# A change to a kernel

A Trainium2 kernel in raw Bass. Each change is traced through the code before it is run; then its result is given, and at the end why.

## The inputs

From the reference program:

~~~python
D_MODEL = 1024
BATCH = 1
SEQ = 1024
DEPTH = 1
CHUNK = 64
HEAD_DIM = 64
N_BRANCH = 4
BRANCH_WIDTH = D_MODEL // N_BRANCH
CONV_WIDTH = 3
SC_WIDTH = BRANCH_WIDTH
SB_HEADS = BRANCH_WIDTH // HEAD_DIM
SB_WIDTH = SB_HEADS * HEAD_DIM
SB_BLOCK = 128
RW_HEADS = BRANCH_WIDTH // HEAD_DIM
RW_WIDTH = RW_HEADS * HEAD_DIM
RW_DECAY_LORA = 64
RW_A_LORA = 64
RW_GATE_LORA = 128
RW_GN_EPS = 64e-5
RW_DECAY_SCALE = math.exp(-0.5)
SG_GROUPS = 4
SG_WIDTH = BRANCH_WIDTH
SG_GROUP_WIDTH = SG_WIDTH // SG_GROUPS
SG_CHUNK = 128
D_FF = ((8 * D_MODEL // 3 + 127) // 128) * 128
RMS_EPS = 1e-6
LN_EPS = 1e-5
SC_OFF = 0
SB_OFF = SC_OFF + 3 * SC_WIDTH
RW_OFF = SB_OFF + 3 * SB_WIDTH
RW_COLS = 3 * RW_WIDTH + RW_DECAY_LORA + RW_A_LORA + RW_GATE_LORA
SG_OFF = RW_OFF + RW_COLS
GATE_OFF = SG_OFF + 2 * SG_WIDTH
IN_COLS = GATE_OFF + N_BRANCH * D_MODEL
D_MIX = D_MODEL
A_HEAD_DIM = 64
A_HEADS = (D_MIX // 2) // A_HEAD_DIM
A_WIDTH = A_HEADS * A_HEAD_DIM
BLOCK = 128
B_HEADS = 8
def setup_inputs(seed=0):
    out = dict(first_inputs(seed))
    for name, value in second_inputs(seed + 1).items():
        if name != "x":
            out[name + "_2"] = value
    return out
def setup_inputs(seed=0):
    import zlib
    import numpy as np
    out = dict(_drawn_inputs(seed))
    spreads = {}
    factors = {'gate_b': 3.707,
     'rw_w2': 4.082,
     'rw_a0': 7.69,
     'rw_k_k': 8.0,
     'rw_k_a': 6.841,
     'rw_gn_g': 7.526,
     'rw_gn_b': 8.0,
     'sg_ln_g': 8.0,
     'sg_ln_b': 8.0,
     'sg_b': 6.434,
     'ffn_norm_g': 2.807,
     'rel_bias_2': 8.0,
     'norm_gain_2': 6.438,
     'a_q_gain_2': 8.0,
     'a_k_gain_2': 8.0,
     'q_c_gain_2': 8.0,
     'kv_c_gain_2': 8.0,
     'qn_gain_2': 8.0,
     'qr_gain_2': 8.0,
     'kn_gain_2': 8.0,
     'kr_gain_2': 8.0}
    for name, (base, spread) in spreads.items():
        noise = np.random.default_rng([zlib.crc32(name.encode()), seed]).standard_normal(out[name].shape)
        drawn = base * np.exp(spread * noise) if base else spread * noise
        out[name] = jnp.asarray(drawn.astype(out[name].dtype))
    for name, factor in factors.items():
        out[name] = (out[name] * factor).astype(out[name].dtype)
    return out
~~~

## The kernel

This version passes the check below. Parts that the changes do not touch are left out, as marked.

~~~python
import itertools
import math
from contextlib import ExitStack
import numpy as np
import concourse.bass as bass
from concourse import mybir
P = 128
T = 1024
D = 1024
KT = D // P
HALF = 512
NB = T // P
BW = 256
BT = BW // P
C = 64
# ... lines 16 to 117 left out
SEMS = (
    "w_split", "prm_clear", "prm_in", "rel_in", "par_in", "h_ready", "x_out", "gate_ready",
    "y_split", "p_ready", "bias_rows", "bias_out", "at_s", "q_split", "kv_split", "pos_in",
    "at_pt_copied0", "at_pt_copied1", "out_taken", "consts", "wsg_copied", "wsg_ready", "masks", "rk_m", "rk_p", "rk_lv",
# ... lines 122 to 129 left out
    "g_split", "h_split", "bias_p", "n2_sq", "n2_ss", "n2_q", "at_z", "at_o_taken", "at_o",
    "at_p", "at_pt", "at_root", "at_half_gated", "rot", "sines",
# ... lines 132 to 148 left out
def hybrid_layers(nc, x, mix_norm_g, w_in, gate_b, sc_conv_w, sc_out, sb_out, rw_mu, rw_w0, rw_w2,
# ... lines 150 to 158 left out
    with ExitStack() as ctx:
# ... lines 160 to 269 left out
        gated = [at(f"gated{z}", [P, T], F32, H0 + o * K) for z, o in enumerate((52, 32))]
# ... lines 271 to 341 left out
        gp = ctx.enter_context(nc.psum_tensor("gp", [P, 2, T], F32))
# ... lines 343 to 410 left out
            return (sum_0, sum_1, sum_2)[e][:, :]
        def x_scale(e):
            return (up_scale, in_scale, fin_scale)[e][:, :]
        def slot(p):
            if P_FFN <= p < P_IN2 and p % 4 >= 2:
                return sm[:, 2 * (p % 2):2 * (p % 2) + 2, :].rearrange("p a b -> p (a b)")
            if P_BR <= p < P_BR + EARLY:
                return sm[:, 2:4, :].rearrange("p a b -> p (a b)")
            return gp[:, p % 2, :]
        def gate_place(d, n):
            return gate_first if n == 0 and d < 2 else gate_in[n]
        def state_place(ch):
            u = ch // 2 % 4
            return sm[:, ch % 2, :].rearrange("p (f u c) -> p f u c", f=2, u=4)[:, :, u, :]
        def up_bank(p, i):
            return bank((0 if p % 2 else 4) + PRODUCT_BANK[i])
        def up_view(p, m):
            pair = sm[:, 2 * m:2 * m + 2, :].rearrange("p a b -> p (a b)")
            return pair if p % 2 else gp[:, m, :]
        def w_slot(n):
            r = n % WRING
            if r >= 4:
                return [w[:, :] for w in w_more[r - 4]]
            c = slice(HALF * (r % 2), HALF * (r % 2) + HALF)
            return w_hi[:, r // 2, c], w_lo[:, r // 2, c]
        def w_quad(n):
            p, i = divmod(n, 7)
            raw = up_raw[p % 2]
            return (raw[:, 0, 0:HALF], w_sum[0][:, :], w_sum[1][:, :], raw[:, 1, 0:HALF], raw[:, 0, HALF:1024],
                    raw[:, 1, HALF:1024], w_sum[1][:, :])[i]
        def down_tiles(c):
            return 4 if c < 5 else 2
        def slot_frees(p):
            return frees_before(p - 2 if P_FFN + 2 <= p < P_IN2 else p)
        def bank(b):
            if b < 4:
                return sm[:, b, :]
            return gp[:, (b - 4) // 2, HALF * (b % 2):HALF * (b % 2) + HALF]
        PAIRS = 2 * NB
        def sb_chunks(m):
            before = sum(n // 4 + 1 for n in range(m))
            return [(c, before + c) for c in range(m // 4 + 1)]
        def sb_blocks(m, c):
            return [2 * k + hh for k in range(2 * c, min(2 * c + 2, m // 2 + 1)) for hh in range(2)]
        def sb_pieces(step):
            starts = [(m, step - SB_START[m]) for m in range(PAIRS)]
            turns = [(m, step - SB_START[m + 1]) for m in range(PAIRS)]
            return ([(m, c - 1) for m, c in turns if 1 <= c <= m // 4 + 1],
                    [(m, c) for m, c in turns if 0 <= c <= m // 4],
                    [(m, c) for m, c in starts if 0 <= c <= m // 8])
        def sb_scores_through(m, c):
            return sum(2 * (n // 8 + 1) for n in range(m)) + 2 * (c + 1)
        def at_unit(u):
            return u // 8 % 4, BLOCK_ORDER[u % 8]
        def at_place(u):
            return u % 4 if u < UNITS else (0, 3, 2, 1)[u % 4]
        def at_chunks(u):
            before = sum(BLOCK_ORDER[n] // 2 + 1 for n in range(u % 8))
            first = PAIR_CHUNKS * (u // 8) + before
            return [(c, first + c) for c in range(at_unit(u)[1] // 2 + 1)]
        def at_blocks(u, c):
            return [2 * k + hh for k in range(2 * c, min(2 * c + 2, at_unit(u)[1] + 1)) for hh in range(2)]
        def in_tile(n):
            return (c_q[:, n, :] if n < 2 else c_kv[:, :] if n == 2 else k_rope[:, :] if n == 3
# ... lines 475 to 484 stand in the diff
        @block.sync
        def _(sp):
            wait = Waits(sp, None)
            def load_weights(t):
                if t >= 2:
                    sp.wait_ge(s["w_split"], t - 1)
                for dst, src in weight_dmas(t):
                    sp.dma_start(dst, src).then_inc(s[f"w_loaded{t % 2}"], 16)
            sp.dma_start(mix_row[:, :], mix_norm_g[0].rearrange("(t p) -> t p", p=P)).then_inc(s["x_in0"], 16)
            for tt in range(NB):
                sp.dma_start(x_tok[:, tt, :], x[0, P * tt:P * tt + P, :]).then_inc(x_landed(tt), 16)
            load_weights(0)
            wait("prm_clear")
            rows = [("gate_b", gate_b[0]), ("sc_w", sc_conv_w[0]),
                    ("mu", rw_mu[0]), ("w0", rw_w0[0]), ("a0", rw_a0[0]), ("k_k", rw_k_k[0]),
                    ("k_a", rw_k_a[0]), ("r_k", rw_r_k[0]), ("gn_g", rw_gn_g[0]), ("gn_b", rw_gn_b[0]), ("ffn_g", ffn_norm_g[0]),
                    ("fin_g", final_norm_g), ("g2", norm_gain_2[0]), ("q_c", q_c_gain_2[0]),
                    ("kv_c", kv_c_gain_2[0])]
            for name, a in rows:
                if name == "sc_w":
                    src = a.rearrange("w (t p) -> (w t) p", p=P)
                elif name == "r_k":
                    src = a.rearrange("(t h) p -> t (h p)", h=2)
                else:
                    src = a.rearrange("(t p) -> t p", p=P)
                r = ROWS[name]
                sp.dma_start(prm[r:r + src.shape[0], 0, :], src).then_inc(s["prm_in"], 16)
            for name, a in (("a_q", a_q_gain_2[0]), ("a_k", a_k_gain_2[0]), ("qn", qn_gain_2[0]), ("kn", kn_gain_2[0]),
                            ("qr", qr_gain_2[0]), ("kr", kr_gain_2[0])):
                r, n = ROWS[name], P // a.shape[0]
                sp.dma_start(prm[r:r + 1, 0, :].rearrange("o (n p) -> o n p", n=n),
                             a.rearrange("(o n p) -> o n p", o=1, n=1).to_broadcast([1, n, P // n])) \
                    .then_inc(s["prm_in"], 16)
            sp.dma_start(rel_rows[0:32, :], rel_bias_2).then_inc(s["rel_in"], 16)
            sp.dma_start(buckets[:, :], bucket_table).then_inc(s["rel_in"], 16)
            sp.dma_start(freq[:, :], rope_freq).then_inc(s["par_in"], 16)
            taps = ffn_conv_w[0].rearrange("w (t p) -> (w t) p", p=P)
            sp.dma_start(prm[:, 1, :], taps[0:P]).then_inc(s["prm_in"], 16)
            sp.dma_start(prm[0:4, 2, :], taps[P:P + 4]).then_inc(s["prm_in"], 16)
            for n, a in enumerate((sg_ln_g[0], sg_ln_b[0])):
                sp.dma_start(row_g[:, n, :], a.partition_broadcast(P)).then_inc(s["par_in"], 16)
            sp.dma_start(lora[0:64, 0, :], rw_w2[0]).then_inc(s["par_in"], 16)
            sp.dma_start(lora[64:128, 0, :], rw_a2[0]).then_inc(s["par_in"], 16)
            sp.dma_start(lora[:, 1, :], rw_g2[0]).then_inc(s["par_in"], 16)
            sp.dma_start(sg_bias[:, :], sg_b[0]).then_inc(s["par_in"], 16)
            sp.dma_start(sg_w_raw[:, :, :], sg_w[0].rearrange("g t s -> t g s")).then_inc(s["par_in"], 16)
            load_weights(1)
            wait("x_turned", 2 * NB)
            sp.dma_start(x_spill, x_t[:, :, :]).then_inc(s["x_out"], 16)
            for t in range(2, T_GATE + 2):
                load_weights(t)
                if t == 4:
                    wait("bias_rows")
                    sp.dma_start(bias_spill, bias_vec[:, :]).then_inc(s["bias_out"], 16)
            for g in range(32):
                load_weights(T_GATE + 2 + g)
                sp.wait_ge(s["gate_ready"], g + 1)
                sp.dma_start(gates_spill[g], gate_out[:, g % 2, :]).then_inc(s[f"gate_stored{g % 2}"], 16)
            for t in range(T_RW + 2, T_BR + 2):
                load_weights(t)
            for z in range(2):
                sp.wait_ge(s[f"gate_stored{z}"], 16 * 16)
            def load_gate(d, n):
                if d:
# ... lines 549 to 682 left out
        def _(pool):
# ... lines 684 to 755 left out
            for g in range(32):
                split_weights(T_GATE + 1 + g)
                for step in (2 * g, 2 * g + 1):
                    for m, c in sb_pieces(step)[2]:
# ... lines 760 to 771 left out
            def rk_levels(ft):
                pool.wait_ge(s["rk_m"], ft + 1)
                for n in range(1, 6):
# ... lines 775 to 783 left out
                    pool.tensor_tensor(m_lv[n % 2][:, :, :, :].rearrange("p h u c -> p (h u) c"),
                                       m_t[:, :, :, :].rearrange("p h u c -> p (h u) c"),
                                       masks[:, 3 + n, :].unsqueeze(1).to_broadcast([P, NCH, C]),
# ... lines 787 to 789 left out
            for ft in range(2):
                ends = small[:, 32 + 16 * ft:48 + 16 * ft].rearrange("p (u q) -> p q u", q=2)
                for q in range(2):
                    ins = pool.tensor_tensor(s_step[ft][:, q], masks[:, 0, :].unsqueeze(1).to_broadcast([P, NB, C]),
                                             ends[:, q].unsqueeze(2).to_broadcast([P, NB, C]), ALU.mult)
# ... lines 795 to 800 left out
            for q, (d, n) in enumerate(MERGE_ORDER):
# ... lines 802 to 816 left out
                pool.tensor_tensor(merged[:, d % 2, :], merged[:, d % 2, :], gated[q % 2][:, :], ALU.add) \
# ... lines 818 to 824 left out
            turn = rope_turn[:, :].rearrange("p (b h c) -> p b h c", b=4, h=2)
            select(turn[:, :, 1, :], [[-32, 4], [-1, 16]], 0, 1, ALU.not_equal, 1.0)
            select(turn[:, :, 0, :], [[-32, 4], [-1, 16]], -16, 1, ALU.not_equal, -1.0)
# ... lines 828 to 895 left out
            for j in range(4):
                pool.wait_ge(s["at_o_taken"], UNITS + NB * (j + 1))
# ... lines 898 to 902 left out
        def _(pe):
# ... lines 904 to 948 left out
            for i in range(2 * NB):
# ... lines 950 to 954 left out
                for k in range(4):
                    mm = pe.transpose(bank(4 + i % 4)[:, P * k:P * k + P],
# ... lines 957 to 1063 left out
            for g in range(32):
# ... lines 1065 to 1067 left out
                for half in range(2):
# ... lines 1069 to 1072 left out
                    outputs, turns, scores = sb_pieces(2 * g + half)
# ... lines 1074 to 1077 left out
                    for m, c in scores:
# ... lines 1079 to 1121 left out
            def rk_products(ft, o, lhs, rhs):
                for u in range(NB):
                    for q in range(2):
                        for hh in range(2):
                            c = slice(P * u + C * q, P * u + C * q + C)
                            mm = pe.matmul(bank(o + hh)[part(q), C * u:C * u + C], lhs[part(hh), c], rhs[part(hh), c],
# ... lines 1128 to 1147 left out
            def rk_turn(n):
# ... lines 1149 to 1155 left out
                for tt in range(NB):
                    mm = pe.transpose(gp[:, 1, P * tt:P * tt + P], src[:, P * tt:P * tt + P], ident[:, :])
                mm.then_inc(s["rk_tok_t"], 1)
            def rk_post(kind, ft, z):
                for u in range(NB):
                    for hh in range(2):
                        for q in range(2):
                            tokens = gp[part(q), z, HALF * hh + C * u:HALF * hh + C * u + C]
                            states = gp[part(hh), z, HALF * q + C * u:HALF * q + C * u + C]
                            o, l, r = {
# ... lines 1166 to 1168 left out
                                "step": (states, xa[ft][part(q), hh, u, :], b_tok[ft][part(q), u, part(hh)]),
# ... lines 1170 to 1173 left out
            def rk_post_0(place):
# ... lines 1175 to 1183 left out
                elif place == 3:
                    pe.wait_ge(s["rk_post0"], 2)
                    rk_post("step", 0, 1)
# ... lines 1187 to 1193 left out
            def rk_rounds(ft, beside):
                pe.wait_ge(s["rk_mats_taken"], 5 * ft + 3)
                for n in range(1, 6):
                    z = 5 * ft + n - 1
                    pe.wait_ge(s["rk_lv"], z + 1)
                    for hh in range(2):
                        if n > 1:
                            pe.wait_ge(s["rk_x_added"], 2 * z - 1 + hh)
                        for u in range(NB):
                            for q in range(2):
                                mm = pe.matmul(bank(hh)[part(q), C * u:C * u + C], m_lv[n % 2][part(q), hh, u, :],
# ... lines 1205 to 1207 left out
                    for hh in range(2):
# ... lines 1209 to 1211 left out
                        for u in range(NB):
                            c = slice(C * u, C * u + C)
                            if n < 5:
                                for q in range(2):
                                    pe.matmul(bank(2 + hh)[part(q), c], inv_t[ft][part(q), hh, u, :],
                                              m_p[part(q), hh, u, :], start=True, stop=True, skip_group_check=True)
                            for q in range(2):
                                mm = pe.matmul(bank(4 + hh)[part(q), c], m_p[part(q), hh, u, :],
# ... lines 1220 to 1244 left out
            def rk_local(ch):
# ... lines 1246 to 1257 left out
                for ft in range(2):
                    for hh in range(2):
                        o = gp[part(hh), ft, HALF * q + C * u:HALF * q + C * u + C]
# ... lines 1261 to 1284 left out
            rk_post("step", 1, 1)
# ... lines 1286 to 1291 left out
            for ch in range(1, NCH):
# ... lines 1293 to 1302 left out
                for ft in range(2):
                    for hh in range(2):
                        mm = pe.matmul(gp[part(hh), ft, HALF * q + C * u:HALF * q + C * u + C], s_all[part(hh), ch, ft, :],
# ... lines 1306 to 1377 left out
                        hi, lo = g_tile[c % 2][k]
                        for half in range(2):
                            cols = slice(HALF * half, HALF * half + HALF)
                            o = slot(p)[:, cols]
                            pe.matmul(o, wh, hi[:, cols], start=(k == 0), stop=False)
                            pe.matmul(o, wh, lo[:, cols], start=False, stop=False)
                            mm = pe.matmul(o, wl, hi[:, cols], start=False, stop=(k == n - 1))
                    mm.then_inc(s["p_ready"], 1)
            def turn_rope(view, place):
                for half in range(2):
                    c = slice(HALF * half, HALF * half + HALF)
                    mm = pe.matmul(sm[:, place + half, :], rope_turn[:, :], view[:, c], start=True, stop=True)
                mm.then_inc(s["rot"], 1)
            wait("quads")
            for n in range(24):
                if n == 0:
                    follow(T_IN2, P_IN2, h_hi, h_lo, "h_split", 1)
                    for z in range(2):
                        pe.wait_ge(s[f"p_free{z}"], frees_before(P_IN2 + z))
                    x_sums(1)
                else:
                    whole(T_IN2 + n, P_IN2 + n, h_hi, h_lo)
                if n == 5:
                    x_sums(2)
                i = n - 1
                if 0 <= i < 12:
                    pe.wait_ge(s["n2_sq"], i + 1)
                    if i >= 2:
                        pe.wait_ge(s["n2_rt"], i - 1)
                    which = ones if i < 3 else quad_ones if i == 3 else head_ones
                    for half in range(2):
                        mm = pe.matmul(sm[:, half, :], which[:, :], nsq[:, HALF * half:HALF * half + HALF],
                                       start=(i != 1), stop=(i != 0), skip_group_check=True)
                    mm.then_inc(s["n2_ss"], 1)
                elif 12 <= i < 16:
                    p = P_IN2 + i
                    pe.wait_ge(s[f"p_free{p % 2}"], frees_before(p) + 1)
                    if i == 12:
                        pe.wait_ge(s["root"], 3)
                    else:
                        pe.wait_ge(s["v_taken"], 8 + i - 12)
                    for tt in range(NB):
                        mm = pe.transpose(sm[:, 2 + tt // 4, P * (tt % 4):P * (tt % 4) + P],
                                          vt_2[:, i - 12, P * tt:P * tt + P], ident[:, :])
                    mm.then_inc(s["v_turned"], 1)
                elif i == 16:
                    pe.wait_ge(s["n2_rt"], 11)
                    pe.wait_ge(s["n2_q"], 3)
                    turn_rope(k_rope, 0)
            pe.wait_ge(s["v_taken"], 12)
            pe.wait_ge(s["rot_used"], 1)
            pe.wait_ge(s["n2_q"], 11)
            def attention(units, scores, s_buf, pt_buf, v, evicted):
                def z(u):
                    if u >= 1:
                        pe.wait_ge(s["at_s"], 2 * u)
                    scores(*at_unit(u))
                def turn(u):
                    pe.wait_ge(s["at_p"], 2 * (u + 1))
                    for c, r in at_chunks(u):
                        if r >= 3:
                            pe.wait_ge(s[f"at_pt_copied{(r - 3) % 2}"], (r - 3) // 2 + 1)
                        for n, b in enumerate(at_blocks(u, c)):
                            k, hh = divmod(b, 2)
                            mm = pe.transpose(bank(4 + r % 3)[:, P * n:P * n + P],
# ... lines 1443 to 1460 stand in the diff
                for u in units[0:3]:
                    z(u)
# ... lines 1463 to 1471 stand in the diff
            def scores_a(j, qb):
                w = P * (qb + 1)
                for a in range(0, w, HALF):
                    m = min(HALF, w - a)
                    for hh in range(2):
                        rows = slice(C * hh, C * hh + C)
                        mm = pe.matmul(sm[:, 2 * hh + a // HALF, 0:m], q_2[rows, j, T - P * qb - P:T - P * qb],
                                       k_2[rows, j, a:a + m], start=True, stop=True)
                        if a + m == w:
                            mm.then_inc(s["at_z"], 1)
            attention(range(UNITS), scores_a, att_s, att_pt, v_2, P_LATENT)
            pe.wait_ge(s["kv_split"], 1)
            pe.wait_ge(s["w_split"], T_UKV + 1)
            def latent(n):
                kind, j = LATENT[n]
                p = P_LATENT + n
                if kind == "r":
                    pe.wait_ge(s["w_split"], T_UQ + 1)
                    pe.wait_ge(s["q_split"], 2)
                elif kind == "q" and j:
                    pe.wait_ge(s["w_split"], T_UQ + 2)
                pe.wait_ge(s[f"p_free{p % 2}"], frees_before(p))
                if kind == "t":
                    pe.wait_ge(s["n2_q"], 11 + 5 + j)
                    for half in range(2):
                        c = slice(HALF * half, HALF * half + HALF)
                        mm = pe.matmul(gp[:, p % 2, c], rope_turn[:, :], q_rope[j][:, c], start=True, stop=True)
                elif kind == "k":
                    mm = product(p, [ring(T_UKV, P * j, P * j + P)], P, ckv_hi, ckv_lo)
                elif kind == "v":
                    wh, wl = ring(T_UKV, HALF, 2 * HALF)
                    for half in range(2):
                        o, c = gp[:, p % 2, HALF * half:HALF * half + HALF], slice(P * (2 * j + half), P * (2 * j + half) + P)
                        pe.matmul(o, ckv_hi[:, 0, c], wh, start=True, stop=False)
                        pe.matmul(o, ckv_lo[:, 0, c], wh, start=False, stop=False)
                        mm = pe.matmul(o, ckv_hi[:, 0, c], wl, start=False, stop=True)
                else:
                    t, c = (T_UQ, P * j) if kind == "r" else (T_UQ, 256) if j == 0 else (T_UQ + 1, P * (j - 1))
                    mm = product(p, [ring(t, 384 * k + c, 384 * k + c + P) for k in range(2)], P, cq_hi, cq_lo)
                mm.then_inc(s["p_ready"], 1)
            def head_sums(i):
                kind = NORMED[i][1]
                pe.wait_ge(s["hn_sq"], i + 1)
                if i >= 2:
                    pe.wait_ge(s["hn_rt"], i - 1)
                for half in range(2):
                    mm = pe.matmul(sm[:, 2 * (i % 2) + half, :], (quad_ones if kind == "r" else head_ones)[:, :],
                                   hsq[:, i % 2, HALF * half:HALF * half + HALF], start=True, stop=True)
                mm.then_inc(s["hn_ss"], 1)
            done = 0
            for n in range(len(LATENT) + 1):
                if n < len(LATENT):
                    latent(n)
                if done < len(NORMED) and NORMED[done][0] < n - (NORMED[done][1] == "k"):
                    head_sums(done)
                    done += 1
            pe.wait_ge(s["hn_rt"], len(NORMED))
            pe.wait_ge(s["n2_q"], 11 + 8)
            pe.wait_ge(s["rope_in0"], past["rope_in0"] + 32)
            def scores_b(j, qb):
                if j >= 2:
                    pe.wait_ge(s["rope_in1"], past["rope_in1"] + 32)
                w = P * (qb + 1)
                q = slice(P * qb, P * qb + P)
# ... lines 1536 to 1586 left out
        def _(act):
# ... lines 1588 to 1618 left out
            for t in range(T_GATE):
# ... lines 1620 to 1623 left out
                ps = gp[:, t % 2, :]
# ... lines 1625 to 1643 left out
            def gate(g):
# ... lines 1645 to 1647 left out
                act.activation(gate_out[:, g % 2, :], gp[:, g % 2, :], ACT.Sigmoid, bias=pcol("gate_b", g)) \
# ... lines 1649 to 1662 left out
            for step in range(64):
                if step % 2:
                    gate(step // 2)
                outputs, turns, scores = sb_pieces(step)
# ... lines 1667 to 1675 left out
                for m, c in scores:
                    sb_sigmoids(m, c)
            def rk_block(i):
                j = RW_ORDER[i]
                act.wait_ge(s["p_ready"], P_RW + i + 1)
                act.activation(zr[:, j, :], gp[:, i % 2, :], ACT.Copy, scale=small[:, 64 + j:65 + j]) \
# ... lines 1682 to 1724 left out
            def tokens_0(n):
                act.wait_ge(s["rk_tok_t"], n + 1)
                ft, kind = divmod(n, 4)
                act.copy((a_tok, b_tok, k_tok, v_tok)[kind][ft][:, :, :],
                         gp[:, 1, :].rearrange("p (u c) -> p u c", u=NB)).then_inc(s["rk_tok0"], 1)
            def post_0(n, dst, z):
                act.wait_ge(s["rk_post"], n)
                act.copy(dst[:, :, :, :].rearrange("p h u c -> p (h u c)"), gp[:, z, :]).then_inc(s["rk_post0"], 1)
            for z in range(10):
                for hh in range(2):
                    act.wait_ge(s["rk_p"], 2 * z + hh + 1)
                    act.copy(m_p[:, hh], bank(hh).rearrange("p (u c) -> p u c", u=NB)).then_inc(s["rk_m_p"], 1)
# ... lines 1737 to 1751 left out
            for ft in range(2):
                act.copy(y_sb[ft].rearrange("p (u q c) -> p q u c", q=2, c=C),
                         gp[:, ft, :].rearrange("p (q u c) -> p q u c", q=2, c=C)).then_inc(s["rk_y_sb"], 1)
# ... lines 1755 to 1910 left out
            for n in range(24):
# ... lines 1912 to 1917 left out
                if n >= 16:
                    act.wait_ge(s["scaled"], 2 * FT + n - 15)
                    dst = z_a[:, n - 16, :] if n < 20 else z_b[:, n - 20, :]
                    act.activation(dst, gp[:, p % 2, :], ACT.Silu).then_inc(s[f"p_free{p % 2}"], 1)
# ... lines 1922 to 1938 left out
            def attention(units, s_buf, pt_buf):
                def exps(u, hh):
                    w = P * (at_unit(u)[1] + 1)
                    act.wait_ge(s["at_s"], 2 * u + hh + 1)
                    act.activation(s_buf[:, at_place(u), hh, 0:w], s_buf[:, at_place(u), hh, 0:w], ACT.Exp, scale=-1.0,
                                   bias=at_small(0, u, hh), accum_out=at_small(1, u, hh)).then_inc(s["at_p"], 1)
                for u in units[0:2]:
                    for hh in range(2):
                        exps(u, hh)
                for u in units:
                    mine = [(c, r) for c, r in at_chunks(u) if r % 2 == 0]
                    for n in range(2):
                        for c, r in (mine[0:1], mine[1:])[n]:
                            b = at_blocks(u, c)
                            act.wait_ge(s["at_pt"], r + 1)
                            act.copy(pt_buf[:, u % 2, b[0]:b[0] + len(b), :],
                                     bank(4 + r % 3)[:, 0:P * len(b)].rearrange("p (b q) -> p b q", q=P)) \
                                .then_inc(s["at_pt_copied0"], 1)
                        if u + 2 in units:
# ... lines 1958 to 1970 left out
            for n in range(len(LATENT) + 1):
                p = P_LATENT + n
                if n < len(LATENT) and LATENT[n][0] in "vr":
                    kind, j = LATENT[n]
                    act.wait_ge(s["p_ready"], p + 1)
                    if kind == "v":
                        act.copy(v_b[:, 2 * j:2 * j + 2, :], gp[:, p % 2, :].rearrange("p (n c) -> p n c", n=2)) \
                            .then_inc(s[f"p_free{p % 2}"], 1)
                    else:
                        act.copy(raw_tile(kind, j), gp[:, p % 2, :]).then_inc(s[f"p_free{p % 2}"], 1)
# ... lines 1981 to 2002 left out
        def _(dve):
# ... lines 2004 to 2010 left out
            for i in range(2 * NB):
                n, g = divmod(i, 2)
                wait("x_t")
                dve.tensor_copy(x_t[:, 4 * g:4 * g + 4, P * n:P * n + P],
                                bank(4 + i % 4).rearrange("p (k c) -> p k c", k=4)).then_inc(s["x_turned"], 1)
# ... lines 2016 to 2067 left out
            wait.after(dve.tensor_tensor(v_sg[:, :, :], v_sg[:, :, :],
                                         row_g[:, 0, :].unsqueeze(1).to_broadcast([P, NB, BW]), ALU.mult))
            dve.tensor_tensor(v_sg[:, :, :], v_sg[:, :, :],
                              row_g[:, 1, :].unsqueeze(1).to_broadcast([P, NB, BW]), ALU.add) \
# ... lines 2072 to 2077 left out
            def gate_mixed(b):
# ... lines 2079 to 2082 left out
                wait.after(dve.tensor_tensor(mixed, mixed, sg_bias_t[:, ft, :].unsqueeze(1).to_broadcast([P, 4, P]),
# ... lines 2084 to 2087 left out
            for n in range(2):
# ... lines 2089 to 2093 left out
                dve.tensor_tensor(cx, gp[:, t % 2, :], sc_c[:, n, :], ALU.mult).then_inc(s[f"p_free{t % 2}"], 1)
# ... lines 2095 to 2114 left out
            def rk_shift(i):
                j, done = RW_ORDER[i], f"p_free{i % 2}"
                dve.wait_ge(s["rk_z"], i + 1)
                dve.scalar_tensor_tensor(zr[:, j, 1:T], gp[:, i % 2, 0:T - 1], pcol("mu", j), zr[:, j, 1:T],
# ... lines 2119 to 2122 left out
            def ends(ft):
                return decay_end(ft).unsqueeze(2).to_broadcast([P, NCH, C])
            def chunks(x):
# ... lines 2126 to 2139 left out
            def prep_keys(ft):
# ... lines 2141 to 2156 left out
                wait.after(dve.tensor_tensor(chunks(f), chunks(zk), ends(ft), ALU.mult))
            def prep_ends(ft):
# ... lines 2159 to 2163 left out
                wait.after(dve.tensor_tensor(chunks(rk_e[ft][:, :]), chunks(rk_b[ft][:, :]), ends(ft), ALU.mult))
# ... lines 2165 to 2183 left out
            def mask(n):
                return masks[:, n, :].unsqueeze(1).to_broadcast([P, NCH, C])
            def four(b):
                v = sm[:, b:b + 2, :].rearrange("p a b -> p (a b)") if b < 4 else gp[:, (b - 4) // 2, :]
                return chunks(v)
# ... lines 2189 to 2202 left out
            def eight(b):
                return bank(b).rearrange("p (u c) -> p u c", u=NB)
# ... lines 2205 to 2219 left out
            def tokens_1(n):
# ... lines 2221 to 2224 left out
                dve.tensor_copy((a_tok, b_tok, k_tok, v_tok)[kind][ft][:, :, :],
                                gp[:, 1, :].rearrange("p (u c) -> p u c", u=NB)).then_inc(s["rk_tok1"], 1)
            def post_xa(ft, n):
                dve.wait_ge(s["rk_post"], n)
                dve.tensor_copy(flat(xa[ft]), chunks(gp[:, 1, :])).then_inc(s["rk_post1"], 1)
            def post_step(ft, n):
                dve.wait_ge(s["rk_diag"], ft + 1)
                dve.wait_ge(s["rk_post"], n)
                dve.tensor_tensor(flat(s_step[ft]), flat(s_step[ft]), chunks(gp[:, 1, :]), ALU.add) \
                    .then_inc(s["rk_post1"], 1)
            def post_q(ft, n, z):
                dve.wait_ge(s["rk_post"], n)
                zq = zr[:, ft, :].rearrange("p (u q c) -> p q u c", q=2, c=C)
                dve.tensor_tensor(zq, zq, gp[:, z, :].rearrange("p (q u c) -> p q u c", q=2, c=C), ALU.add) \
# ... lines 2239 to 2259 left out
            def gate_product(q):
# ... lines 2261 to 2266 left out
                o = merged[:, d % 2, :] if n == 0 else gated[q % 2][:, :]
# ... lines 2268 to 2334 left out
            for d in range(KT):
# ... lines 2336 to 2338 left out
                dve.tensor_tensor(x_mid[:, d, :], gp[:, p % 2, :], x_back[:, d % 2, :], ALU.add) \
# ... lines 2340 to 2462 left out
                wait("rope_mid")
                dve.tensor_tensor(view, view, tmp, ALU.add).then_inc(s["rot_used"], 1)
            dve.wait_ge(s["root"], 2)
            for n in range(24):
                p = P_IN2 + n
                dve.wait_ge(s["p_ready"], p + 1)
                ps = gp[:, p % 2, :]
                if n < 16:
                    dst = in_tile(n)[:, ::-1] if 4 <= n < 8 else in_tile(n)
                    dve.tensor_tensor(dst, ps, in_scale[:, :], ALU.mult).then_inc(s[f"p_free{p % 2}"], 1)
                else:
                    dve.tensor_tensor(ps, ps, in_scale[:, :], ALU.mult).then_inc(s["scaled"], 1)
                if 2 <= n < 13:
                    n2_normed(n - 1)
                if n == 2:
                    wait("pos_in", 16)
                    wait.after(dve.tensor_copy(ang[:, :], pos_i[:, :]))
                    wait.after(dve.tensor_scalar(ang[:, :], ang[:, :], freq[:, :], None, ALU.mult))
                elif n == 3:
                    wait.after(dve.tensor_scalar(turns[:, :], ang[:, :], 1.0 / (2 * math.pi), ROUND, ALU.mult, ALU.add))
                    wait.after(dve.tensor_scalar(turns[:, :], turns[:, :], -ROUND, None, ALU.add))
                elif n == 4:
                    for part in TURN:
                        wait.after(dve.scalar_tensor_tensor(ang[:, :], turns[:, :], -part, ang[:, :],
                                                            ALU.mult, ALU.add))
                elif 6 <= n < 10:
                    dve.wait_ge(s["root"], 3)
                    for k in range(2 * n - 12, 2 * n - 10):
                        dve.scalar_tensor_tensor(x_mid[:, k, :], x_mid[:, k, :], pcol("fin_g", k), fin_scale[:, :],
                                                 ALU.mult, ALU.mult).then_inc(s["x_normed"], 1)
                elif n == 10:
                    dve.wait_ge(s["x_normed"], KT)
                    wait.after(dve.tensor_scalar(sin_t[:, :], ang[:, :], -PI_IN, PI_IN, ALU.max, ALU.min))
                    wait.after(dve.tensor_scalar(ang[:, :], ang[:, :], math.pi / 2, None, ALU.add))
                elif n == 11:
                    wait.after(dve.tensor_scalar(turns[:, :], ang[:, :], math.pi, -2 * math.pi, ALU.is_gt, ALU.mult))
                    wait.after(dve.tensor_tensor(ang[:, :], ang[:, :], turns[:, :], ALU.add))
                    wait.after(dve.tensor_scalar(cos_t[:, :], ang[:, :], -PI_IN, PI_IN, ALU.max, ALU.min))
                    dve.tensor_copy(small[:, 80:81], ones[:, 0:1]).then_inc(s["angles"], 1)
                elif 13 <= n < 17:
                    if n == 13:
                        dve.wait_ge(s["x_out"], 32)
                    wait("v_turned")
                    dve.tensor_copy(v_2[:, :, P * (n - 13):P * (n - 12)],
                                    sm[:, 2:4, :].rearrange("p a (n c) -> p (a n) c", c=P)).then_inc(s["v_taken"], 1)
                elif n == 17:
                    dve.wait_ge(s["sines"], 2)
                    dve.wait_ge(s["n2_q"], 3)
                    add_rope(k_rope[:, :], 0, k_tmp[:, :])
            def attention(units, table_of, s_buf, pt_buf, gate, step, beside=lambda u: None):
                def scores(u, hh):
                    w = P * (at_unit(u)[1] + 1)
                    dve.wait_ge(s["at_z"], 2 * u + hh + 1)
                    tab = table_of(u, hh)
                    a = 0 if u < UNITS else HALF - w // 2
                    dve.tensor_tensor_reduce(
                        out=s_buf[:, at_place(u), hh, 0:w],
                        in0=sm[:, 2 * hh:2 * hh + 2, :].rearrange("p a b -> p (a b)")[:, a:a + w],
                        in1=tab[:, T - w:T], scale=1.0, scalar=3e38, op0=ALU.add, op1=ALU.min,
                        accum_out=at_small(0, u, hh)).then_inc(s["at_s"], 1)
                def roots(u):
                    dve.wait_ge(s["at_p"], 2 * (u + 1))
                    dve.reciprocal(at_small(2, u), at_small(1, u)).then_inc(s["at_root"], 1)
                for u in units[0:3]:
# ... lines 2527 to 2554 stand in the diff
                    dve.wait_ge(s[f"table_in{j % 3}"], 32 * (j // 3 + 1))
                return table[:, (j - 1) % 2, hh, :] if j else table_0[:, hh, :]
            def latent_low(u):
                if u == 0:
                    dve.wait_ge(s["c_high"], 1)
                    dve.tensor_tensor(ckv_lo[:, 0, :], c_kv[:, :], ckv_hi[:, 0, :].bitcast(F32), ALU.subtract) \
                        .then_inc(s["kv_split"], 1)
            attention(range(UNITS), bias_table, att_s, att_pt, z_a, -1, latent_low)
            def c_low(k):
                dve.wait_ge(s["c_high"], k + 2)
                dve.tensor_tensor(cq_lo[:, k, :], c_q[:, k, :], cq_hi[:, k, :].bitcast(F32), ALU.subtract) \
                    .then_inc(s["q_split"], 1)
            def head_normed(i):
                n, kind, j = NORMED[i]
                raw = raw_tile(kind, j)
                dve.wait_ge(s["hn_rt"], i + 1)
                if kind == "r":
                    dve.scalar_tensor_tensor(raw, raw, q_scaled[:, 1:2], hrt[:, i % 2, :],
                                             ALU.mult, ALU.mult).then_inc(s["n2_q"], 1)
                    return
                gain = pcol("kn") if kind == "k" else q_scaled[:, 0:1]
                dve.scalar_tensor_tensor(raw, raw, gain, hrt[:, i % 2, :], ALU.mult, ALU.mult).then_inc(s["n2_q"], 1)
            def q_roped(j):
                wait("rope_mid")
                dve.tensor_tensor(q_rope[j][:, :], q_rope[j][:, :], rope_tmp[:, :], ALU.add).then_inc(s["rot_used"], 1)
            def cos_part(j):
                dve.tensor_tensor(q_rope[j][:, :], q_rope[j][:, :], cos_t[:, :], ALU.mult).then_inc(s["rope_mid"], 1)
            at = {n: i for i, (n, _, _) in enumerate(NORMED)}
            for n in range(len(LATENT)):
                if n < len(LATENT):
                    kind, j = LATENT[n]
                    p = P_LATENT + n
                    done = s[f"p_free{p % 2}"]
                    if kind in "kqt":
                        dve.wait_ge(s["p_ready"], p + 1)
                    if n in (2, 4):
                        c_low(n // 2 - 1)
                    if kind == "t":
                        if j:
                            dve.wait_ge(s["rot_used"], 2)
                        dve.tensor_tensor(rope_tmp[:, :], gp[:, p % 2, :], sin_t[:, :], ALU.mult).then_inc(done, 1)
                        if j == 0:
                            cos_part(0)
                    elif kind in "kq":
                        dve.tensor_copy(raw_tile(kind, j), gp[:, p % 2, :]).then_inc(done, 1)
                if n - 2 in at and n < 15:
                    head_normed(at[n - 2])
                if n == 13:
                    q_roped(0)
            for z in range(2):
                dve.wait_ge(s[f"p_free{z}"], frees_before(P_OUT))
            wait("causal")
            def late_heads(u):
                if u == UNITS:
                    head_normed(8)
                    cos_part(1)
                    q_roped(1)
                elif u == UNITS + 1:
                    head_normed(9)
                else:
                    dve.wait_ge(s["n2_q"], 11 + len(NORMED))
            attention(range(UNITS, 2 * UNITS), lambda u, hh: causal, att_s, att_pt, z_b, 1, late_heads)
            for d in range(KT):
                p = P_OUT + d
                dve.wait_ge(s["p_ready"], p + 1)
# ... lines 2620 to 2622 left out
                if d < KT - 1:
                    dve.tensor_tensor(x_out[:, d % 2, :], gp[:, p % 2, :], x_back2[:, d % 2, :], ALU.add) \
                        .then_inc(s[f"p_free{p % 2}"], 1)
                    continue
                for half in range(2):
                    c = slice(HALF * half, HALF * half + HALF)
                    dve.wait_ge(s["p_ready"], p + 1 + half)
                    dve.tensor_tensor(x_out[:, d % 2, c], gp[:, p % 2, c], x_back2[:, d % 2, c], ALU.add) \
# ... lines 2631 to 2665 left out
~~~

## The check

Each version is built for the chip and then run in the instruction-level simulator with its race detector on. The run must end, and the outputs must be finite and agree with the reference within bounds. A version can fail by a data race, a semaphore race, a deadlock, NaN or inf, wrong values, a read of memory that it has not written, or a refusal by the build. The simulator fills memory that was never written with NaN and refuses most reads of bytes that still belong to an earlier tile.

## Change 1, to the kernel above

~~~diff
--- before.py
+++ after.py
@@ -475,10 +475,10 @@
                     else q_2[:, n - 4, :] if n < 8 else k_2[:, n - 8, :] if n < 12 else vt_2[:, n - 12, :])
         def raw_tile(kind, j):
             return (k_tile[:, j, 0, :] if kind == "k" else q_rope[j][:, :] if kind == "r" else q_tile[j][:, :])
-        def at_o_place():
-            return gp[:, 1, HALF:HALF + P]
-        def at_share_place():
-            return gp[:, 1, HALF + P:HALF + 2 * P]
+        def at_o_place(u):
+            return gp[:, 1, HALF + P * (u % 2):HALF + P * (u % 2) + P]
+        def at_share_place(u):
+            return gp[:, 1, HALF + 2 * P + P * (u % 2):HALF + 3 * P + P * (u % 2)]
         def at_small(kind, u, hh=None):
             c = 96 + 8 * kind + 2 * (u % 4)
             return small[:, c:c + 2] if hh is None else small[:, c + hh:c + hh + 1]
@@ -1443,18 +1443,18 @@
                                               s_buf[:, at_place(u), hh, P * k:P * k + P], ident[:, :])
                         mm.then_inc(s["at_pt"], 1)
                 def output(u):
-                    if u >= 1:
-                        pe.wait_ge(s["at_o_taken"], u)
+                    if u >= 2:
+                        pe.wait_ge(s["at_o_taken"], u - 1)
                     j, qb = at_unit(u)
                     pe.wait_ge(s["at_root"], u + 1)
                     for hh in range(2):
-                        pe.matmul(at_share_place()[C * hh:C * hh + C, :], at_small(2, u, hh).to_broadcast([P, C]),
+                        pe.matmul(at_share_place(u)[C * hh:C * hh + C, :], at_small(2, u, hh).to_broadcast([P, C]),
                                   ident[:, :], start=True, stop=True, skip_group_check=True)
                     for c, r in at_chunks(u):
                         pe.wait_ge(s[f"at_pt_copied{r % 2}"], r // 2 + 1)
                         for b in at_blocks(u, c):
                             k, hh = divmod(b, 2)
-                            mm = pe.matmul(at_o_place()[C * hh:C * hh + C, :],
+                            mm = pe.matmul(at_o_place(u)[C * hh:C * hh + C, :],
                                            v[:, k, C * (2 * j + hh):C * (2 * j + hh) + C], pt_buf[:, u % 2, b, :],
                                            start=(k == 0), stop=(k == qb), skip_group_check=True)
                     mm.then_inc(s["at_o"], 1)
@@ -1463,9 +1463,9 @@
                 for parity in range(2):
                     pe.wait_ge(s[f"p_free{parity}"], frees_before(evicted))
                 for u in units:
-                    turn(u)
                     if u + 3 in units:
                         z(u + 3)
+                    turn(u)
                     output(u)
                 pe.wait_ge(s["at_s"], 2 * (units[-1] + 1))
                 pe.wait_ge(s["at_o_taken"], units[-1] + 1)
@@ -2527,28 +2527,34 @@
                     for hh in range(2):
                         scores(u, hh)
                     beside(u)
-                for u in units[0:2]:
-                    roots(u)
-                for u in units:
-                    for c, r in at_chunks(u):
-                        if r % 2:
-                            b = at_blocks(u, c)
-                            dve.wait_ge(s["at_pt"], r + 1)
-                            dve.tensor_copy(pt_buf[:, u % 2, b[0]:b[0] + len(b), :],
-                                            bank(4 + r % 3)[:, 0:P * len(b)].rearrange("p (b q) -> p b q", q=P)) \
-                                .then_inc(s["at_pt_copied1"], 1)
-                    if u + 3 in units:
-                        scores(u + 3, 0)
-                    if u + 2 in units:
-                        roots(u + 2)
-                    if u + 3 in units:
-                        scores(u + 3, 1)
+                def gated(u):
                     dve.wait_ge(s["at_o"], u + 1)
                     j, qb = at_unit(u)
                     z = gate[:, j, P * qb:P * qb + P]
-                    dve.tensor_tensor(z, z, at_o_place()[:, ::step], ALU.mult).then_inc(s["at_half_gated"], 1)
+                    dve.tensor_tensor(z, z, at_o_place(u)[:, ::step], ALU.mult).then_inc(s["at_half_gated"], 1)
                     dve.wait_ge(s["at_half_gated"], u + 1)
-                    dve.tensor_tensor(z, z, at_share_place()[:, ::step], ALU.mult).then_inc(s["at_o_taken"], 1)
+                    dve.tensor_tensor(z, z, at_share_place(u)[:, ::step], ALU.mult).then_inc(s["at_o_taken"], 1)
+                def copied(u, chunks):
+                    for c, r in chunks:
+                        b = at_blocks(u, c)
+                        dve.wait_ge(s["at_pt"], r + 1)
+                        dve.tensor_copy(pt_buf[:, u % 2, b[0]:b[0] + len(b), :],
+                                        bank(4 + r % 3)[:, 0:P * len(b)].rearrange("p (b q) -> p b q", q=P)) \
+                            .then_inc(s["at_pt_copied1"], 1)
+                roots(units[0])
+                for u in units:
+                    mine = [(c, r) for c, r in at_chunks(u) if r % 2]
+                    if u + 1 in units:
+                        roots(u + 1)
+                    if u + 3 in units:
+                        scores(u + 3, 0)
+                    copied(u, mine[0:1])
+                    if u + 3 in units:
+                        scores(u + 3, 1)
+                    copied(u, mine[1:])
+                    if u > units[0]:
+                        gated(u - 1)
+                gated(units[-1])
             def bias_table(u, hh):
                 j = at_unit(u)[0]
                 if u % 8 == 0 and hh == 0:
~~~

### Trace

1. The diff, hunk by hunk.
- Hunk 1: `at_o_place` and `at_share_place` take `u` and alternate by `u % 2` inside `gp[:, 1, HALF:...]`.
- Hunk 2 (PE `output`): the wait on `at_o_taken` drops from `u` to `u - 1`; the matmuls write the new places.
- Hunk 3 (PE loop): `z(u + 3)` moves ahead of `turn(u)`.
- Hunk 4 (DVE): `roots` runs one unit ahead instead of two; copies are interleaved with `scores`; the gating of unit u is delayed one trip, as `gated(u - 1)`. Semaphores: `at_o`, `at_o_taken`, `at_half_gated`, `at_root`, `at_pt`, `at_pt_copied1`, `at_s`, `at_p`.

2. Addresses. `gp` is `[P, 2, T]` fp32, so `gp[:, 1, 512:1024]` is 512 fp32 columns, 2 KiB, and it is exactly `bank(7)`: `gp[:, (7 - 4) // 2, HALF:2*HALF]`. With P = 128:
- even u: o at columns 512..640, share at 768..896;
- odd u: o at 640..768, share at 896..1024.
All four are in bounds and disjoint, and all four lie in bank 7. The transposes use `bank(4 + r % 3)`, banks 4 to 6, so they do not meet these columns. The two new slots are two halves of one bank, not two banks.

3. First reads. Columns 768..1024 are new to this use. `output(u)` writes both partition halves (`C * hh`, hh = 0, 1) of share and o, and `at_o` fires on the last matmul. MATMULs complete in program order on TensorE, so the wait `at_o >= u + 1` in `gated(u)` covers the share matmuls too. No unwritten byte is read.

4. Accumulation bits. In `output(u)` the share matmuls come first, with `start=True, stop=True`. The o group for hh starts at k == 0 on partitions 0..63 or 64..127, which are different quadrants. A `start` clears bits only, not data, so the o values of unit u − 1 in the other columns survive. All groups of unit u − 1 are finished before `output(u)` begins on the same engine. The sums stay right.

5. Byte reuse. Slot `u % 2` was last read by `gated(u - 2)`. Its second instruction raises `at_o_taken` to u − 1, counting one per unit from 0, and PE waits `pe.wait_ge(s["at_o_taken"], u - 1)`. The first instruction of `gated` is ordered before the second by `at_half_gated`. Per byte the reuse is ordered.

6. Bank use. Is the DVE read of bank 7 in `gated(u - 1)` ordered against the PE writes of bank 7 in `output(u)`? Trip u = 1:
- PE `output(1)` has no `at_o_taken` wait, since `u >= 2` is false. It waits `at_root >= 2`, which `roots(1)` raises at the head of DVE trip 0. The share matmuls then write columns 896..1024 on all 128 partitions.
- The o matmuls wait `at_pt_copied{r % 2}` for the chunks of unit 1. The odd chunks come from `copied(1, ...)`, which DVE issues just before `gated(0)`.
- `gated(0)` waits only `at_o >= 1` and `at_half_gated >= 1`, then reads columns 512..640 and 768..896 on all 128 partitions.
Before `output(1)` PE also runs `z(4)` (wait `at_s >= 8`, met in DVE trip 0) and `turn(1)` (waits on `at_p` and on copies of earlier chunks). None of these follows `gated(0)`, and `gated(0)` follows nothing in `output(1)`. So the two are unordered in both directions.

7. Middle and last trips. For u = 10, PE waits `at_o_taken >= 9`, which is `gated(8)`; `gated(9)` reads 640..768 and 896..1024 while `output(10)` writes 512..640 and 768..896. The release of the last o matmuls of unit u is the last `at_pt_copied` increment, and on DVE the next instruction after `copied(u, mine[1:])` is `gated(u - 1)`. The two accesses are therefore started by nearly the same event. The last trip has the same shape: `gated(units[-1] - 1)` beside `output(units[-1])`. The old wait `at_o_taken >= u` closed this, since PE entered bank 7 only after DVE had left it. The Trainium skill, page PSUM — Partial Sum Buffer, states that two different engines on one bank and 32-partition quadrant collide even at disjoint columns, and that PSUM must be guarded by bank and quadrant rather than by address. Both sides here cover all four quadrants. This is a PSUM bank conflict.

8. Hunk 3, score banks. `z(u + 3)` waits `at_s >= 2 * (u + 3)`, that is both `scores` of unit u + 2, issued in DVE trip u − 1 (or the prologue for u = 0). That wait also frees `sm`. Its own order against the `sm` readers is unchanged.

9. Deadlock test, trip u. DVE: `roots(u + 1)` needs `at_p >= 2(u + 2)`. ACT runs exps of units 0 and 1 up front; the lines that issue exps(u + 2) are left out, but they stand inside ACT trip u, so exps(u + 1) belongs to trip u − 1 and needs only `turn(u - 1)` and scores from DVE trip u − 2. `scores(u + 3, 0)` needs `z(u + 3)`, which PE issues after `output(u - 1)`; that needs `gated(u - 3)`, `roots(u - 1)` and the copies of u − 1, all in earlier DVE trips. `turn(u)` needs the copy of chunk r − 3. With four chunks r0..r0+3, the last transpose needs the copy of r0: either ACT's first copy or DVE's `mine[0:1]`, neither of which needs more than `at_pt >= r0 + 1`. `scores(u + 3, 1)` needs only `z(u + 3)`, already issued. `gated(u - 1)` needs `output(u - 1)`. No cycle appears.

10. `s_buf` reuse. `scores(u + 3, 0)` writes place `at_place(u + 3)`, last read by `turn(u - 1)`. PE issues `z(u + 3)` after `turn(u - 1)`, and `at_z` fires on a later matmul, so completion in order closes it.

11. `small` columns. Kind 1 of unit u + 3 shares columns with unit u − 1; `roots(u - 1)` read them in trip u − 2, before the scores that release those exps. `roots(u + 1)` overwrites kind 2 of unit u − 3, read by `output(u - 3)`; DVE waited `at_o >= u - 1` in `gated(u - 2)` during trip u − 1. For u + 1 = 4 that is `gated(1)`, which covers `output(0)`. Ordered.

12. `pt_buf` reuse. The copies of unit u overwrite slot `u % 2`, read by `output(u - 2)`. They wait `at_pt`, raised by `turn(u)`, which PE issues after `output(u - 1)`. That is enough. Semaphore totals are unchanged: one `at_root`, `at_half_gated` and `at_o_taken` increment per unit, so Pool's wait `UNITS + NB * (j + 1)` is still met.

13. Weighing. No operand is newly illegal, no space grows, counts agree and no cycle was found. The one fault is in steps 6 and 7: the PE writes of `output(u)` and the DVE reads of `gated(u - 1)` share bank 7 on all quadrants with no semaphore between them, from u = 1 of the first attention onward and on every trip. A detector that compared bytes only would see disjoint columns, which leaves some room for a pass, but the check counts a PSUM bank conflict as a data race. The forecast is a failure by data race on bank 7.

Verdict before the run: it fails with a data race (chance of passing: 12 in 100).

### Result

The version failed with a data race.

~~~text
PsumBankConflict: PSUM bank conflict (core 0): DVE READ(gp) and the earlier PE WRITE(gp) both use PSUM bank 3, partitions 0-31, and nothing orders them: the earlier instruction is PE instruction #10156 and engine DVE is only synchronized with PE instructions through #10147.
Prior Instruction I-13794 :  PE Matmult out=[dt.float32@gp_set+1664:[[2048, 64], [1, 128]]] in=[dt.float32@att_pt_281_set+2304:[[4096, 128], [1, 128]], dt.float32@v_2_262_set+512:[[4096, 128], [1, 64]]] start_tensor_calc=False stop_tensor_calc=False tile_size=(128, 64) tile_position=(0, 0) 
Current Instruction I-20718 : DVE TensorTensor wait:S[at_o]>=1 out=[dt.float32@z_a_263_set:[[4096, 128], [1, 128]]] in=[dt.float32@z_a_263_set:[[4096, 128], [1, 128]], dt.float32@gp_set+1663:[[2048, 128], [-1, 128]]] op=AluOpType.mult  update:S[at_half_gated]++1
~~~

## Trying a fix

Step 6 found it. Bank 3 of `gp` is `bank(7)`; PE #10156 writes odd `o` at 1664 in `output(1)`, while `gated(0)` reads even `o` reversed from 1663 after `at_o>=1`. DVE knows PE only through #10147. Restoring the whole-bank wait `at_o_taken >= u` suffices.

~~~diff
--- before.py
+++ after.py
@@ -1444,6 +1444,6 @@
                         mm.then_inc(s["at_pt"], 1)
                 def output(u):
-                    if u >= 2:
-                        pe.wait_ge(s["at_o_taken"], u - 1)
+                    if u >= 1:
+                        pe.wait_ge(s["at_o_taken"], u)
                     j, qb = at_unit(u)
                     pe.wait_ge(s["at_root"], u + 1)
~~~

Each `output(u)` now starts after `gated(u - 1)` has read both places, and that gating waits for `output(u - 1)`, so bank 7 is ordered both ways. The new risk is a cycle: `gated(u - 1)` follows copies of unit u, but of PE these need only `turn(u)`, and the scores need only `z(u + 3)`, both issued before `output(u)`. Counts stay equal. Left-out waits or a second hidden race leave a small doubt. Chance of passing: 91 in 100.

The patched version passed the check.

The pass confirms that `at_o_taken >= u` removes the reported conflict and that the run ends without a deadlock; the patched version was not run on a chip. The patch cures the fault. It gives up the overlap of `output(u)` with `gated(u - 1)`, so the two slots no longer buy any. The printed code shows no spare bank for one slot: scores use `sm`, transposes banks 4 to 6. Hunks 3 and 4 were not tested alone.

## Why change 1 failed

The rule comes from the Trainium skill, page PSUM — Partial Sum Buffer, and the message agrees: two engines must be ordered per bank and 32-partition quadrant, even on different columns. The original kernel had the same matmuls and reads, protected by `pe.wait_ge(s["at_o_taken"], u)`.

A chip could be harmed too: that page reports a collision error and mostly wrong data for the colliding reader when such accesses overlap.

The trace in hindsight. Steps 6 and 7 decided it, by the true cause.

Step 13's "on every trip" is false for u = `UNITS`, the first trip of the second attention: PE has already passed `pe.wait_ge(s["at_o_taken"], units[-1] + 1)`, and that DVE trip has no `gated(u - 1)`.

Step 9 placed exps(u + 2) from left-out ACT lines. The failing run did not confirm its finding of no cycle; the patched version, with the stronger wait in `output(u)`, ran to its end. The failing result settles step 13's doubt: the check compares banks and quadrants, not bytes only. The trace named no second fault, and the patched version showed none.

To carry over. When a change double-buffers a PSUM result and relaxes the producer's wait by one trip, compute the bank and quadrants of each slot. If both slots share a bank and quadrant, the PE write of one slot still needs a semaphore order against the other engine's read of the other slot.
